# A change to a kernel

A Trainium2 kernel in raw Bass. Each change is traced through the code before it is run; then its result is given, and at the end why.

## The inputs

From the reference program:

~~~python
D_MODEL = 1024
BATCH = 1
SEQ = 256
DEPTH = 2
CHUNK = 64
N_A = DEPTH // 2
N_B = DEPTH - N_A
N_DENSE = (DEPTH + 1) // 2
N_MOE = DEPTH // 2
GMLP_CHUNK = 128
A_FFN = 6 * D_MODEL
A_HALF = A_FFN // 2
A_GROUPS = 8
A_GROUP_DIM = A_HALF // A_GROUPS
B_HEAD_DIM = 64
B_HEADS = D_MODEL // B_HEAD_DIM
Q_BLOCK = 128
D_FF = ((8 * D_MODEL // 3 + 255) // 256) * 256
N_EXPERTS = 8
TOP_K = 2
D_EXPERT = 7 * D_MODEL // 2
RMS_EPS = 1e-6
NEG_INF = -1e30
HEAD_DIM = 64
ROT_DIM = HEAD_DIM // 4
ROPE_THETA = 500000.0
DIL_GROUPS = ((128, 1), (512, 4), (2048, 16))
HEADS_PER_DIL_GROUP = 2
N_HEADS_A = len(DIL_GROUPS) * HEADS_PER_DIL_GROUP
N_HEADS_B = 6
N_HEADS_M = 4
MOBA_BLOCK = 256
MOBA_TOPK = 3
MOBA_Q_CHUNK = 32
N_MEM = 256
D_FF_2 = 4 * D_MODEL
N_BRANCH = 3
WIDTH_A = N_HEADS_A * HEAD_DIM
WIDTH_A_OUT = HEADS_PER_DIL_GROUP * HEAD_DIM
WIDTH_B = N_HEADS_B * HEAD_DIM
WIDTH_M = N_HEADS_M * HEAD_DIM
D_IN = 3 * WIDTH_A + 3 * WIDTH_B + WIDTH_M + N_BRANCH * D_MODEL
def setup_inputs(seed=0):
    out = dict(first_inputs(seed))
    for name, value in second_inputs(seed + 1).items():
        if name != "x":
            out[name + "_2"] = value
    return out
def setup_inputs(seed=0):
    import zlib
    import numpy as np
    out = dict(_drawn_inputs(seed))
    spreads = {}
    factors = {'a_v_norm_g': 3.173,
     'kv_norm_g': 8.0,
     'kv_b_f': 3.658,
     'k_norm_g': 3.925,
     'b_norm_g': 4.478,
     'q_norm_g': 8.0,
     'norm_mix_2': 3.945,
     'norm_mem_2': 8.0}
    for name, (base, spread) in spreads.items():
        noise = np.random.default_rng([zlib.crc32(name.encode()), seed]).standard_normal(out[name].shape)
        drawn = base * np.exp(spread * noise) if base else spread * noise
        out[name] = jnp.asarray(drawn.astype(out[name].dtype))
    for name, factor in factors.items():
        out[name] = (out[name] * factor).astype(out[name].dtype)
    return out
~~~

## The kernel

This version passes the check below. Parts that the changes do not touch are left out, as marked.

~~~python
from contextlib import ExitStack
import concourse.bass as bass
from concourse import mybir
F32 = mybir.dt.float32
F32R = mybir.dt.float32r
BF16 = mybir.dt.bfloat16
I32 = mybir.dt.int32
U32 = mybir.dt.uint32
ALU = mybir.AluOpType
ACT = mybir.ActivationFunctionType
AX = mybir.AxisListType
P = 128
S = 256
NT = S // P
D = 1024
KC = D // P
BANK = 512
# ... lines 18 to 27 left out
N_EXP = 8
D_EXP = 3584
NS = D_EXP // BANK
# ... lines 31 to 40 left out
UNIT = 2048
RING = 3
AHEAD = RING - 1
E_RAW = 7
C_ID, C_TRI, C_IOTA, C_ONES, C_COS = 0, 128, 256, 384, 640
# ... lines 46 to 99 left out
T_NUM, T_BANK, T_PREV = {}, {}, {}
def number_fills():
    last = [None, None]
    for where, keys in (("first", T_FIRST), ("layer", T_LAYER)):
        if where == "layer":
            last = [None, None]
        for n, k in enumerate(keys):
            bank = k[-1] % 2
# ... lines 108 to 134 left out
N_EU = len(EXPERT)
# ... lines 136 to 173 left out
def program(nc, x, mem, cst_d, masks_d, sml_d, gv_d, gfin_d, a_w_spatial, kv_f, m_w_router, w_first, w_expert,
            w_layer, out):
    ctx = ExitStack()
    with ctx:
        def sb(name, shape, dt=F32):
            return ctx.enter_context(nc.sbuf_tensor(name, shape, dt))
        def sem(name):
            return ctx.enter_context(nc.semaphore(name))
# ... lines 182 to 185 left out
        raw = sb("raw", [P, RING, UNIT])
        w_hi = sb("w_hi", [P, RING, UNIT], F32R)
        w_lo = sb("w_lo", [P, RING, UNIT], F32R)
# ... lines 189 to 193 left out
        t_lo = sb("t_lo", [P, KC, S], F32R)
# ... lines 195 to 218 left out
        iota8 = cst[:, C_IOTA:C_IOTA + N_EXP]
# ... lines 220 to 248 left out
        mif = slab(1, NT * 8, at=D + 48).rearrange("p (t n) -> p t n", t=NT)
        gw = slab(1, NT * 4, at=D + 64).rearrange("p (t n) -> p t n", t=NT)
        one1 = slab(1, NT * 8, at=D + 80).rearrange("p (t n) -> p t n", t=NT)
        chosen = slab(1, NT * 8, at=D + 96).rearrange("p (t n) -> p t n", t=NT)
        gate1 = slab(1, NT * 8, at=D + 112).rearrange("p (t n) -> p t n", t=NT)
        gate2 = slab(1, NT * 8, at=D + 128).rearrange("p (t n) -> p t n", t=NT)
        gates = slab(1, NT * 16, at=D + 144).rearrange("p (t n) -> p t n", t=NT)
        place = slab(1, NT * 16, at=D + 176).rearrange("p (t n) -> p t n", t=NT)
# ... lines 257 to 263 left out
        Y = ctx.enter_context(nc.psum_tensor("Y", [P, 4, BANK], F32))
        U = ctx.enter_context(nc.psum_tensor("U", [P, 2, BANK], F32))
        T = ctx.enter_context(nc.psum_tensor("T", [P, 2, BANK], F32))
        logit_bank = Y[:, 0:2, :].rearrange("p a n -> p (a n)")
        o_bank = T[:, :, :].rearrange("p a n -> p (a n)")
        p_sb = gu[:, :, :].rearrange("p a n -> p (a n)")
        pT_sb = pr[:, :, :].rearrange("p a n -> p (a n)")
        def pair(n):
            return [U[:, t, :] for t in range(NT)] if n % 2 == 0 else [Y[:, t, :] for t in range(NT)]
        side = [Y[:, NT + t, :] for t in range(NT)]
        def branch_banks(br):
            return {0: [Y[:, 0, :], Y[:, 1, :]], 2: [U[:, 0, :], U[:, 1, :]], 1: [Y[:, 2, :], Y[:, 3, :]]}[br]
        def gathered(e):
            slot = e % 3
            if slot == 2:
                return t_hi[:, :, SLOTS:2 * SLOTS], t_lo[:, :, SLOTS:2 * SLOTS]
# ... lines 280 to 291 stand in the diff
            return pair(1 if key[1] == 1 else 0)
        def gate_unit(b):
            return ("in", NQ + GATES[b // 2]), b % 2
        s_const = sem("s_const")
        s_x = [sem(f"s_x{t}") for t in range(NT)]
# ... lines 297 to 299 left out
        half_hi = sem("half_hi")
        half_lo = sem("half_lo")
        s_mask = sem("s_mask")
        s_wsp = sem("s_wsp")
        s_gv = sem("s_gv")
# ... lines 305 to 310 stand in the diff
        s_zero = sem("s_zero")
        s_bf = sem("s_bf")
        loaded = [sem(f"loaded{i}") for i in range(RING)]
        hi_ready = sem("hi_ready")
        lo_ready = sem("lo_ready")
# ... lines 316 to 357 left out
        r_exp = sem("r_exp")
# ... lines 359 to 364 left out
        e_used = sem("e_used")
# ... lines 366 to 368 left out
        e_glo = sem("e_glo")
# ... lines 370 to 377 left out
        e_y = sem("e_y")
# ... lines 379 to 415 left out
        def four_keys(g, half):
            part = kT if g < 2 else k_more
            return part[0:HD, 4 * (g % 2) + half:4 * (g % 2) + 4:2, :]
        def four_queries(g, half):
            return qz[0:HD, 4 * g + half:4 * g + 4:2, :]
        def turned_heads(name, g, half):
# ... lines 422 to 445 left out
        def _(sp):
# ... lines 447 to 449 left out
            half = slice(0, UNIT // 2)
            sp.dma_start(raw[:, 0, half], w_first[0, :, half]).then_inc(s_half, 16)
            half = slice(UNIT // 2, UNIT)
            sp.dma_start(raw[:, 0, half], w_first[0, :, half]).then_inc(loaded[0], 16)
            for u in range(1, N_FIRST):
                if u == 1:
                    sp.dma_start(h[:, 1, :], x[0, P:S, :]).then_inc(s_x[1], 16)
                if u >= RING:
                    sp.wait_ge(lo_ready, u + 1 - RING)
# ... lines 459 to 462 left out
            with sp.Fori(0, npass) as ps:
                base = sp.snap(ps * N_EU)
                for k in range(N_EU):
                    if k == E_RAW - RING:
                        sp.wait_ge(lo_ready, N_FIRST)
                    sp.wait_ge(e_lo, base + (k + 1))
# ... lines 469 to 474 left out
            for l in range(DEPTH):
                for u in range(N_FIRST, N_FIRST + N_LAYER):
# ... lines 477 to 479 left out
                    sp.wait_ge(lo_ready, l * N_LAYER + (u + 1 - RING))
# ... lines 481 to 503 left out
        def _(act):
            at = [0]
            def hi(u, l=None):
                s = unit_slot(u)
                n = LANDED[u]
                act.wait_ge(loaded[s], n if l is None else l * (N_LAYER // RING * 16) + n)
# ... lines 510 to 572 left out
            def split_hidden(key, chunks, l=None):
                buf = key[1] % 2
                for b in range(chunks // 2):
# ... lines 576 to 578 left out
                    act.activation(d.rearrange("p k n -> p (k n)"), T[:, T_BANK[k], :], ACT.Copy).then_inc(t_split, 1)
# ... lines 580 to 605 left out
            def pT_copy(i, l):
                act.wait_ge(p_turned, item_no(i, l))
                act.activation(pT_sb[:, 0:BANK], U[:, 0, :], ACT.Copy).then_inc(pT_a, 1)
# ... lines 609 to 611 left out
            for n, (landed, signal) in enumerate(((s_half, half_hi), (loaded[0], hi_ready))):
                half = slice(n * UNIT // 2, (n + 1) * UNIT // 2)
                act.wait_ge(landed, 16)
                act.activation(w_hi[:, 0, half], raw[:, 0, half], ACT.Copy).then_inc(signal, 1)
# ... lines 616 to 623 left out
            def spatial():
                for j in range(1, NT * A_GROUPS, 2):
                    t, g = j // A_GROUPS, j % A_GROUPS
                    act.wait_ge(t_filled, filled(("sp", j)))
                    act.activation(v_a[:, t, g * A_GD:(g + 1) * A_GD], T[:, T_BANK["sp", j], 0:A_GD], ACT.Identity,
# ... lines 629 to 691 left out
            for t in range(NT):
                act.activation(xr_hi[:, t, :], h[:, t, :], ACT.Copy, scale=late("M", t)).then_inc(xr_rounded, 1)
            act.wait_ge(r_diff, 1)
            act.activation(gw[:, :, 1:2], gw[:, :, 0:1], ACT.Exp).then_inc(r_exp, 1)
            act.activation(sd[:, 0:1], gw[:, 0, 0:1], ACT.Silu)
            act.wait_ge(unit_used, N_FIRST)
            act.sem_inc(e_used, RING)
            def gather_hi(m, f, half, n):
                act.wait_ge(e_gath, n)
                dest = gathered(2 * m + half)[0]
                for i in range(2):
                    k = 2 * f + i
                    last = act.activation(dest[:, k, :], turned_gather(m, f, i, half), ACT.Copy,
                                          scale=sml[:, G_M + k:G_M + k + 1])
                last.then_inc(e_ghi, 1)
            def output():
                for n in range(2):
                    last = act.activation(ye_hi[:, n * BANK:(n + 1) * BANK], Y[:, n, :], ACT.Copy)
                last.then_inc(e_yhi, 1)
            npass = act.alloc_register("npass")
            with act.Fori(0, npass) as ps:
                gath0 = act.snap(ps * (2 * N_EXP))
                glo0 = act.snap(ps * (4 * N_EXP))
                base = act.snap(ps * N_EU)
                ld = act.snap(ps * (N_EU // E_RAW * 16))
                step0 = act.snap(ps * N_STEP)
                k = 0
                def e_hi_next():
                    nonlocal k
                    s = unit_slot(k)
                    act.wait_ge(e_loaded[k % E_RAW], ld + (k // E_RAW + 1) * 16)
                    act.wait_ge(e_used, base + (k + 1))
                    act.activation(w_hi[:, s, :], e_raw(k), ACT.Copy).then_inc(e_hi, 1)
                    k += 1
# ... lines 726 to 740 stand in the diff
                        e_ahead(EU["up", g, 0])
# ... lines 742 to 747 stand in the diff
                    act.activation(gu[:, 0, :], U[:, 0, :], ACT.Silu).then_inc(e_silu, 1)
                    if g >= 1:
                        e_ahead(EU["dn", g - 1, 1])
# ... lines 751 to 756 stand in the diff
                            gather_hi(m, f, half, gath0 + (4 * m + f + 1))
                e_ahead(N_EU)
                act.wait_ge(r_done, 1)
                act.reg_load(npass, npass_i[0:1, 0:1])
            passes = act.value_load(npass_i[0:1, 0:1], min_val=1, max_val=2)
            act.wait_ge(e_used, passes * N_EU + RING)
            output()
            for l in range(DEPTH):
# ... lines 765 to 798 left out
                act.activation(t_hi[:, 0:4, P:S], T[:, 0, :].rearrange("p (k n) -> p k n", k=4), ACT.Copy).then_inc(t_split, 1)
                act.wait_ge(t_filled, filled(("oT2", 3), l))
                act.activation(t_hi[:, 4:6, P:S], T[:, 1, 0:S].rearrange("p (k n) -> p k n", k=2), ACT.Copy).then_inc(t_split, 1)
# ... lines 802 to 807 left out
                root("U", NT, l)
                mlp("mu", "md", NU, 4, 2, ACT.Relu, "U", l)
# ... lines 810 to 814 left out
        def _(dve):
            at = [0]
            steps = [0]
            def order(ins):
                steps[0] += 1
                ins.then_inc(v_step, 1)
                dve.wait_ge(v_step, steps[0])
# ... lines 822 to 830 left out
            def square_sums(src, scratch):
                for t in range(NT):
                    last = dve.scalar_tensor_tensor(scratch(t), src[:, t, :], 1.0, src[:, t, :], ALU.mult, ALU.mult,
                                                    accum_out=ss[:, t:t + 1])
                order(last)
# ... lines 836 to 838 left out
            def row_factors(key, l=None):
                dve.tensor_scalar(var[:, 0:NT], ss[:, 0:NT], 1.0 / D, EPS, ALU.mult, ALU.add).then_inc(n_var, 1)
# ... lines 841 to 844 left out
            def inverse(n, key, l=None):
                dve.wait_ge(n_sd, norm_no(key, l))
                order(refine(n, rs[:, 0:n]))
            def refine(n, dest, start=0):
                c = slice(start, start + n)
                order(dve.reciprocal(rs[:, c], sd[:, c]))
                order(dve.tensor_tensor(sd[:, c], rs[:, c], rs[:, c], ALU.mult))
                order(dve.tensor_tensor(sd[:, c], sd[:, c], var[:, c], ALU.mult))
                order(dve.tensor_scalar(sd[:, c], sd[:, c], -0.5, 1.5, ALU.mult, ALU.add))
                return dve.tensor_tensor(dest, rs[:, c], sd[:, c], ALU.mult)
            def split_rows(name, hi_d, lo_d, gain, l=None, groups=4, start=0):
                for g in range(start, groups):
# ... lines 857 to 859 left out
                    if gain is None:
                        last = dve.tensor_tensor(lo_d[:, k0:k0 + 4, tok], T[:, b, :].rearrange("p (k n) -> p k n", k=4),
                                                 hi_d[:, k0:k0 + 4, tok].bitcast(F32), ALU.subtract)
                    else:
                        for i in range(4):
                            last = dve.scalar_tensor_tensor(lo_d[:, k0 + i, tok], T[:, b, i * P:(i + 1) * P],
                                                            gain[:, k0 + i:k0 + i + 1], hi_d[:, k0 + i, tok].bitcast(F32),
                                                            ALU.mult, ALU.subtract)
# ... lines 868 to 928 left out
            def softmax(items, beside, finish, l=None):
                for i in range(-1, len(items)):
                    if i >= 0:
                        n = sum(len(o[1]) for o in items[i][1]) * P
                        dve.wait_ge(p_turned, item_no(i, l))
                        dve.tensor_copy(pT_sb[:, BANK:n], U[:, 1, 0:n - BANK]).then_inc(pT_v, 1)
# ... lines 935 to 952 left out
            dve.memset(t_lo[:, 4:8, :].bitcast(F32), 0.0).then_inc(s_warm, 1)
            dve.wait_ge(s_const, 32)
            split_rows("nA", x_hi, x_lo, gains(G_A), groups=2)
            for n, (rounded, signal) in enumerate(((half_hi, half_lo), (hi_ready, lo_ready))):
                half = slice(n * UNIT // 2, (n + 1) * UNIT // 2)
# ... lines 958 to 967 left out
            for c in range(NA):
                ahead(("av", c, 1))
                if c == 3:
                    for i in range(2):
                        dve.wait_ge(t_filled, filled(("wsT", i)))
                        dve.tensor_copy(wsT[:, 4 * i:4 * i + 4, :].rearrange("p g n -> p (g n)"),
                                        T[:, T_BANK["wsT", i], :]).then_inc(t_done, 1)
# ... lines 975 to 993 left out
            dve.tensor_scalar(var[:, 0:NT], ss[:, :], 1.0 / A_HALF, EPS, ALU.mult, ALU.add).then_inc(n_var, 1)
            inverse(NT, "V")
            for t in range(NT):
                dve.tensor_scalar(wsr[:, t, :, :].rearrange("p g i -> p (g i)"), wsT[:, :, :].rearrange("p g i -> p (g i)"),
                                  rs[:, t:t + 1], None, ALU.mult).then_inc(v_ready, 1)
            ahead(("au", 0, 1))
            for j in range(0, NT * A_GROUPS, 2):
                t, g = j // A_GROUPS, j % A_GROUPS
                dve.wait_ge(t_filled, filled(("sp", j)))
                dve.tensor_scalar(v_a[:, t, g * A_GD:(g + 1) * A_GD], T[:, T_BANK["sp", j], 0:A_GD],
                                  sml[:, G_BT + g:G_BT + g + 1], None, ALU.add).then_inc(sp_v, 1)
# ... lines 1005 to 1025 left out
            def head_norm(rows, key, after):
                for t in range(NT):
                    order(dve.tensor_tensor(sq_t[:, t, :], rows[:, t, :], rows[:, t, :], ALU.mult))
                    last = dve.tensor_reduce(var[:, t * HEADS:(t + 1) * HEADS],
                                             sq_t[:, t, :].rearrange("p (o d) -> p o d", d=HD), AX.X, ALU.add)
                order(last)
                dve.tensor_scalar(var[:, :], var[:, :], 1.0 / HD, EPS, ALU.mult, ALU.add).then_inc(n_var, 1)
                ahead(after)
                inverse(2 * HEADS, key)
                for t in range(NT):
                    r3 = rows[:, t, :].rearrange("p (o d) -> p o d", d=HD)
                    last = dve.tensor_tensor(r3, r3, rs[:, t * HEADS:(t + 1) * HEADS].unsqueeze(2).to_broadcast([P, HEADS, HD]),
                                             ALU.mult)
                last.then_inc(v_ready, 1)
            ahead(("kv", 0, 1))
            split_rows("nB", t_hi, t_lo, gains(G_B), groups=2)
            ahead(("kv", 1, 0))
            split_rows("nB", t_hi, t_lo, gains(G_B), start=2)
            ahead(("kv", 1, 1))
            dve.wait_ge(t_filled, filled(("fT", 0)))
            order(dve.tensor_copy(fe[0:HEADS, :], T[0:HEADS, 0, S:2 * S]))
            dve.tensor_tensor(fz[0:HEADS, :], T[0:HEADS, 0, 0:S], fe[0:HEADS, :], ALU.mult).then_inc(t_done, 1)
            dve.wait_ge(t_done, filled(("fT", 0)))
            order(dve.tensor_scalar(fz[0:HEADS, :], fz[0:HEADS, :], sml[0:HEADS, G_BF:G_BF + 1], None, ALU.add))
            order(dve.tensor_scalar(fe[0:HEADS, :], fz[0:HEADS, :], -1.0, None, ALU.mult))
            dve.tensor_tensor(fa[0:HEADS, :], fe[0:HEADS, :], fz[0:HEADS, :], ALU.min).then_inc(f_z, 1)
            dve.wait_ge(s_wr, 16)
            order(dve.tensor_copy(wr2[:, :, 0:N_EXP], wr))
# ... lines 1054 to 1056 left out
            dve.tensor_scalar(fa[0:HEADS, :], fe[0:HEADS, :], 1.0, None, ALU.add).then_inc(f_z, 1)
# ... lines 1058 to 1060 left out
            order(dve.scalar_tensor_tensor(fa[0:HEADS, :], fz[0:HEADS, :], 0.0, fe[0:HEADS, :], ALU.min, ALU.subtract))
            dve.tensor_tensor_scan(ncum[0:HEADS, :], ones2[0:HEADS, :], fa[0:HEADS, :], 0.0, ALU.mult, ALU.subtract).then_inc(ncum_ready, 1)
            def even_heads(name, dest, g, gain):
                dve.wait_ge(t_filled, filled((name, g)))
                dve.tensor_scalar(dest(g, 0), turned_heads(name, g, 0), gain[0:HD, :], None, ALU.mult).then_inc(t_done, 1)
# ... lines 1066 to 1082 left out
            def output_gate(t):
                dve.tensor_tensor(xr[:, t, :], xr[:, t, :], gate_t[:, t, :], ALU.mult).then_inc(xr_ready, 1)
# ... lines 1085 to 1114 left out
            order(dve.tensor_copy(lg, U[:, :, N_EXP:2 * N_EXP]))
            order(dve.tensor_tensor(lg, U[:, :, 0:N_EXP], lg, ALU.add))
            for t in range(NT):
                last = dve.max(mx8[:, t, :], lg[:, t, :])
            order(last)
            for t in range(NT):
                last = dve.max_index(mi8[:, t, :], mx8[:, t, :], lg[:, t, :])
            order(last)
            order(dve.tensor_copy(mif, mi8))
            for t in range(NT):
                last = dve.tensor_scalar(one1[:, t, :], iota8, mif[:, t, 0:1], None, ALU.is_equal)
            order(last)
            for t in range(NT):
                last = dve.scalar_tensor_tensor(chosen[:, t, :], iota8, mif[:, t, 1:2], one1[:, t, :], ALU.is_equal, ALU.add)
            last.then_inc(r_chosen, 1)
            for t in range(NT):
                last = dve.scalar_tensor_tensor(gw[:, t, 0:1], mx8[:, t, 1:2], mx8[:, t, 0:1], late("M", t),
                                                ALU.subtract, ALU.mult)
            last.then_inc(r_diff, 1)
            def dispatch(m):
                for t in range(NT):
                    for half in range(2):
                        e = 2 * m + half
# ... lines 1138 to 1164 stand in the diff
                dve.wait_ge(e_ghi, n)
                rounded, dest = gathered(2 * m + half)
                for i in range(2):
                    k = 2 * f + i
                    last = dve.scalar_tensor_tensor(dest[:, k, :], turned_gather(m, f, i, half),
                                                    sml[:, G_M + k:G_M + k + 1], rounded[:, k, :].bitcast(F32),
                                                    ALU.mult, ALU.subtract)
                last.then_inc(e_glo, 1)
            def output_lo(n):
                dve.wait_ge(e_yhi, n)
                for b in range(2):
                    c = slice(b * BANK, (b + 1) * BANK)
                    last = dve.tensor_tensor(ye_lo[:, c], Y[:, b, :], ye_hi[:, c].bitcast(F32), ALU.subtract)
                last.then_inc(e_y, 1)
            def add_gated(e, j, bank):
                hs = h[:, j // 2, j % 2 * BANK:(j % 2 + 1) * BANK]
                return dve.scalar_tensor_tensor(hs, bank, gates[:, j // 2, e:e + 1], hs, ALU.mult, ALU.add)
# ... lines 1182 to 1184 left out
            in_loop = [Y[:, 2, :], Y[:, 3, :], Y[:, 2, :], Y[:, 3, :]]
            with dve.Fori(0, npass) as ps:
                n0 = dve.snap(ps * N_EXP)
                base = dve.snap(ps * N_EU)
                step0 = dve.snap(ps * N_STEP)
                gath0 = dve.snap(ps * (4 * N_EXP))
                scat0 = dve.snap(ps * (N_EXP * E_SCAT))
                k = 0
                def e_lo_next():
                    nonlocal k
                    s = unit_slot(k)
                    dve.wait_ge(e_hi, base + (k + 1))
                    dve.tensor_tensor(w_lo[:, s, :], e_raw(k), w_hi[:, s, :].bitcast(F32), ALU.subtract).then_inc(e_lo, 1)
                    k += 1
# ... lines 1199 to 1211 stand in the diff
                        e_ahead(EU["up", g, 0])
                        output_lo(n0 + (e + 1))
# ... lines 1214 to 1219 stand in the diff
                        e_ahead(EU["dn", g - 1, 1])
                    dve.wait_ge(e_thi, step0 + (g + 1))
# ... lines 1222 to 1227 stand in the diff
                    if s == 3:
                        dve.wait_ge(e_turn, n0 + (e + 1))
                        dve.tensor_copy(comb, Y[:, 2, 0:S]).then_inc(e_comb, 1)
                    for f in FILLS[s] if e % 2 == 1 and e + 1 < N_EXP else ():
                        m = (e + 1) // 2
                        for half in range(2):
                            gather_lo(m, f, half, gath0 + gathered_no(m, f, 1))
                e_ahead(N_EU)
                order_pass = dve.tensor_scalar(place[:, :, 0:N_EXP], place[:, :, 0:N_EXP], -float(SLOTS), None, ALU.add)
                order_pass.then_inc(e_pass, 1)
                dve.wait_ge(e_pass, ps + 1)
                dispatch(0)
            output_lo(npass * N_EXP + 1)
            for l in range(DEPTH):
# ... lines 1242 to 1250 left out
                def add_last(t):
                    if l > 0:
                        return add_tile(t)
                    add_gated(N_EXP - 1, 2 * t, Y[:, 2 * t, :])
                    return add_gated(N_EXP - 1, 2 * t + 1, Y[:, 2 * t + 1, :])
# ... lines 1256 to 1267 left out
                split_rows("nMem", t_hi, t_lo, layer_gain(l, 1), l, groups=2)
                ahead(("in", 2, 1), l)
                split_rows("nMem", t_hi, t_lo, layer_gain(l, 1), l, start=2)
# ... lines 1271 to 1274 left out
                for t in range(NT):
# ... lines 1276 to 1281 left out
                    for f, (a, b) in enumerate(((x1, cs), (x2, sn), (x2, cs), (x1, sn))):
                        last = dve.tensor_tensor(rot[:, f], a, b, ALU.mult)
                    order(last)
                    dve.tensor_tensor(x1, rot[:, 0], rot[:, 1], ALU.subtract)
                    last = dve.tensor_tensor(x2, rot[:, 2], rot[:, 3], ALU.add)
                    if t == 0:
                        order(last)
# ... lines 1289 to 1294 left out
                for g in range(4):
                    dve.wait_ge(t_filled, filled(("qT2", g), l))
                    for half in range(2):
                        r = slice(half * HD, (half + 1) * HD)
                        last = dve.tensor_scalar(qz[r, 4 * g + half:4 * g + 4:2, :],
                                                 T[r, T_BANK["qT2", g], :].rearrange("p (k n) -> p k n", k=2),
                                                 HD ** -0.5, None, ALU.mult)
                    last.then_inc(t_done, 1)
                ahead_gate(1)
                for g in range(4):
                    dve.wait_ge(t_filled, filled(("kT2", g), l))
                    dve.tensor_copy(kT[:, 2 * g:2 * g + 2, :].rearrange("p k n -> p (k n)"),
                                    T[:, T_BANK["kT2", g], :]).then_inc(t_done, 1)
# ... lines 1308 to 1311 left out
                for g, n in ((2, 4), (3, 2)):
                    dve.wait_ge(t_split, split(("oT2", g), l))
                    k = slice(4 * (g - 2), 4 * (g - 2) + n)
                    dve.tensor_tensor(t_lo[:, k, P:S], T[:, g % 2, 0:n * P].rearrange("p (k n) -> p k n", k=n),
                                      t_hi[:, k, P:S].bitcast(F32), ALU.subtract).then_inc(t_done, 1)
                def gate_branch(br, t, src):
                    for n in range(2):
                        gs = gat[:, t, br * D + n * BANK:br * D + (n + 1) * BANK]
                        last = dve.tensor_tensor(gs, gs, src(t, n), ALU.mult)
# ... lines 1321 to 1327 left out
                def two_branches(t):
                    dve.wait_ge(branch, pj_no(2, t, l))
                    order(dve.tensor_tensor(xr[:, t, :], gat[:, t, 0:D], gat[:, t, 2 * D:3 * D], ALU.add))
                def all_branches(t):
                    branch_sums(1, t)
                    dve.wait_ge(branch, pj_no(1, t, l))
                    dve.tensor_tensor(xr[:, t, :], xr[:, t, :], gat[:, t, D:2 * D], ALU.add).then_inc(xr_ready, 1)
# ... lines 1335 to 1354 left out
            for t in range(NT):
# ... lines 1356 to 1362 left out
                dve.tensor_scalar(var[:, one], ss[:, one], 1.0 / D, EPS, ALU.mult, ALU.add).then_inc(n_var, 1)
# ... lines 1364 to 1367 left out
                dve.scalar_tensor_tensor(xr[:, t, :], h[:, t, :], rs[:, one], gfin, ALU.mult, ALU.mult).then_inc(xr_ready, 1)
        @block.tensor
        def _(pe):
# ... lines 1371 to 1467 left out
            def fill(key, l=None):
# ... lines 1469 to 1471 left out
                return T[:, T_BANK[key], :]
            def turn_rows(name, rows, l=None, groups=4, start=0):
                for g in range(start, groups):
                    bank = fill((name, g), l)
                    t, k0, tok = token_tile(g)
                    for i in range(4):
                        c = (k0 + i) * P
                        last = pe.transpose(bank[:, i * P:(i + 1) * P], rows[:, t, c:c + P], ident)
                    last.then_inc(t_filled, 1)
            def turn_hidden(key, chunks, l=None):
                pe.wait_ge(hid_ready, hid(key, l))
                for b in range(chunks // 2):
                    k = (*key, b) if chunks == 4 else key
                    bank = fill(k, l)
                    for i in range(2):
                        for t in range(NT):
                            c = (2 * b + i) * P
                            last = pe.transpose(bank[:, i * S + t * P:i * S + (t + 1) * P], pr[:, t, c:c + P], ident)
# ... lines 1490 to 1494 left out
            def mlp(name, dname, n_chunks, chunks, per, between, l=None, moved=None):
                def downs(c, units):
                    last_fill = (name, c, chunks // 2 - 1) if chunks == 4 else (name, c)
                    pe.wait_ge(t_done, filled(last_fill, l))
                    for i in units:
                        sl = slice(4 * (c % 2) + 2 * i, 4 * (c % 2) + 2 * i + 2)
                        key = (dname, c, i) if per == 2 else (dname, c)
                        down(key, t_hi[:, sl, :], t_lo[:, sl, :], c == 0 and i == 0, False, l)
# ... lines 1503 to 1523 left out
                down_last_two([(dname, m, i) if per == 2 else (dname, m) for m, i in last_two],
                              [(t_hi[:, k:k + 2, :], t_lo[:, k:k + 2, :]) for k in k0], between, l)
            def spatial():
                for j in range(NT * A_GROUPS):
                    t, g = j // A_GROUPS, j % A_GROUPS
                    pe.wait_ge(v_ready, t + 1)
                    if j < 2:
                        bank = fill(("sp", j))
                    else:
                        pe.wait_ge((sp_v, sp_a)[j % 2], j // 2)
                        bank = T[:, T_BANK["sp", j], :]
                    pe.matmul(bank[:, 0:A_GD], wsr[:, t, g, :], v_a[:, t, g * A_GD:(g + 1) * A_GD], start=True, stop=True)\
                        .then_inc(t_filled, 1)
            def turn_o0(chunks, l=None):
                pe.wait_ge(*((xr_ready, xr_no("O0")) if l is None else (o_done, o_no(0, l))))
                for c in range(chunks):
                    last = pe.transpose(Y[:, c // 4, c % 4 * P:(c % 4 + 1) * P], xr[:, 0, c * P:(c + 1) * P], ident)
                last.then_inc(o0_turned, 1)
            def softmax(items, value, beside, l=None):
# ... lines 1543 to 1562 left out
                for i in range(len(items)):
# ... lines 1564 to 1566 left out
                    for j in range(n):
                        last = pe.transpose(U[:, j // 4, j % 4 * P:(j % 4 + 1) * P], p_sb[:, j * P:(j + 1) * P], ident)
# ... lines 1569 to 1576 left out
                    if i >= 1 and items[i - 1][0] != t:
                        pe.wait_ge(o_done, o_no(t - 1, l))
                    j = 0
                    for o, tiles in outs:
                        for m, tile in enumerate(tiles):
                            last = pe.matmul(o_bank[:, o * HD:(o + 1) * HD], pT_sb[:, j * P:(j + 1) * P], value(tile),
# ... lines 1583 to 1591 stand in the diff
            x_rows = lambda t: pe.wait_ge(s_x[t], 16)
            turn_first("nA", h, x_rows)
            keep_warm(18)
            for c in range(NA):
                if c == 0:
                    up_moved(("av", 0), pair(0), "nA", h, x_rows)
                else:
                    project(("av", c), c, x_hi, x_lo)
                if c == 2:
                    pe.wait_ge(s_wsp, 16)
                    for i in range(2):
                        bank = fill(("wsT", i))
                        for q in range(4):
                            last = pe.transpose(bank[:, q * P:(q + 1) * P], ws[:, 4 * i + q, :], ident)
# ... lines 1606 to 1609 left out
            def forget_rows():
                pe.wait_ge(f_wf, 1)
                bank = fill(("fT", 0))
                for kc in range(KC):
                    w_f = [wf2[:, kc, n * HEADS:(n + 1) * HEADS] for n in range(2)]
                    for n, (w, part) in enumerate(((w_f[0], x_hi), (w_f[0], x_lo), (w_f[1], x_hi))):
                        last = pe.matmul(bank[0:HEADS, 0:S], w, part[:, kc, :],
# ... lines 1617 to 1619 left out
                for t in range(NT):
                    last = pe.matmul(bank[0:HEADS, S + t * P:S + (t + 1) * P], ones[:, 0:HEADS], diag[:, t, :], start=True, stop=True)
                last.then_inc(t_filled, 1)
            def turn_heads(name, rows, groups):
                for g in groups:
# ... lines 1625 to 1627 left out
                    bank = fill((name, g))
                    for i in range(2):
                        for t in range(NT):
                            c = (2 * g + i) * P
                            last = pe.transpose(bank[:, i * S + t * P:i * S + (t + 1) * P], rows[:, t, c:c + P], ident)
                    last.then_inc(t_filled, 1)
            for n in range(4):
                if n == 0:
                    up_moved(QKVG[0], pair(0), "nKV", h, h_tile("F"))
                else:
# ... lines 1638 to 1642 left out
                    for hf in range(2):
                        up_unit(QKVG[n], hf, pair(n), *((x_hi, x_lo) if QKVG[n][0] == "kv" else (t_hi, t_lo)))
# ... lines 1645 to 1667 left out
            def beside1(i):
                for n in BESIDE1[i + 1]:
                    u, t = n // NT, n % NT
                    beside_half(("bi", 2 + u // 2), u % 2, t, t_hi, t_lo, signal=bi_tile0 if n == 6 else None)
            softmax(ITEMS1, lambda tile: v_t[:, tile[2], tile[3][1] * HD:(tile[3][1] + 1) * HD], beside1)
            pe.wait_ge(o0_done, o0_no())
            o_tile = lambda t: pe.wait_ge(xr_ready, xr_no("O"))
            out_moved("bo", "oT", xr, o_tile, lambda: turn_first("nM", h, h_tile("B")), beside_first=True)
            pe.wait_ge(r_wr, 1)
            for t in range(NT):
# ... lines 1678 to 1702 stand in the diff
                t, n = j // 2, j % 2
                c = slice(n * BANK, (n + 1) * BANK)
                pe.matmul(bank, comb[:, t * P:(t + 1) * P], ye_hi[:, c], start=True, stop=False)
                pe.matmul(bank, comb[:, t * P:(t + 1) * P], ye_lo[:, c], start=False, stop=True).then_inc(e_scat, 1)
            npass = pe.alloc_register("npass")
            with pe.Fori(0, npass) as ps:
                disp0 = pe.snap(ps * (N_EXP // 2))
                n0 = pe.snap(ps * N_EXP)
                base = pe.snap(ps * N_EU)
                step0 = pe.snap(ps * N_STEP)
                gath0 = pe.snap(ps * (4 * N_EXP))
# ... lines 1714 to 1731 stand in the diff
                            w = slice(q * BANK, (q + 1) * BANK)
                            last = products(U[:, j // 2, :], g_hi[:, kc, :], g_lo[:, kc, :], w_hi[:, r, w], w_lo[:, r, w],
                                            kc == 0, kc == KC - 1)
                        last.then_inc(e_used, 1)
                def e_down(g, units):
# ... lines 1737 to 1744 stand in the diff
                        r = unit_slot(k)
                        pe.wait_ge(e_lo, base + (k + 1 + E_RAW))
                        for q in range(2):
                            c = 4 * (g % 2) + 2 * i + q
                            for n in range(2):
                                w = slice(q * D + n * BANK, q * D + (n + 1) * BANK)
                                last = products(Y[:, n, :], t_hi[:, c, 0:SLOTS], t_lo[:, c, 0:SLOTS], w_hi[:, r, w], w_lo[:, r, w],
                                                s == 0 and i == 0 and q == 0, s == NS - 1 and i == 1 and q == 1)
                        last.then_inc(e_used, 1)
                for g in range(N_STEP):
                    e, s = g // NS, g % NS
                    e_up(g)
                    if g >= 1:
# ... lines 1758 to 1763 stand in the diff
                                pe.wait_ge(e_add, scat0 + (e * E_SCAT + j - 1))
                            put_back(j, Y[:, 2 + j % 2, :])
                    if s == 3:
                        pe.wait_ge(e_add, scat0 + (e * E_SCAT + 4))
                        for t in range(NT):
                            c = slice(e % 2 * SLOTS, (e % 2 + 1) * SLOTS)
                            last = pe.transpose(Y[:, 2, t * P:(t + 1) * P], disp[e // 2 % 2][:, t, c].bitcast(F32), ident)
                        last.then_inc(e_turn, 1)
                    for f in FILLS[s] if e % 2 == 1 and e + 1 < N_EXP else ():
                        m = (e + 1) // 2
                        if f == 0:
                            pe.wait_ge(e_disp, disp0 + (m + 1))
                        elif f == 1:
                            pe.wait_ge(e_comb, n0 + (e + 2))
# ... lines 1778 to 1783 stand in the diff
                    last.then_inc(e_tf, 1)
                    if g >= 1:
                        e_down(g - 1, (1,))
                e_down(N_STEP - 1, (0, 1))
                pe.wait_ge(r_done, 1)
                pe.reg_load(npass, npass_i[0:1, 0:1])
            passes = pe.value_load(npass_i[0:1, 0:1], min_val=1, max_val=2)
            pe.wait_ge(e_y, passes * N_EXP + 1)
            pe.wait_ge(e_comb, passes * N_EXP + 1)
            pe.wait_ge(e_glo, passes * (4 * N_EXP))
            for j in range(E_SCAT):
                put_back(j, Y[:, j, :])
            for l in range(DEPTH):
# ... lines 1797 to 1807 left out
                project(("mk", 0), NQ, t_hi, t_lo, l)
                def gates(b):
# ... lines 1810 to 1817 left out
                gates(0)
# ... lines 1819 to 1823 left out
                for name, cols in (("qT2", q_at), ("kT2", k_at)):
                    for g in range(4):
                        bank = fill((name, g), l)
                        for i in range(2):
                            rows, c = cols[2 * g + i]
                            for t in range(NT):
                                last = pe.transpose(bank[:, i * S + t * P:i * S + (t + 1) * P], rows[:, t, c:c + P], ident)
                        last.then_inc(t_filled, 1)
                    gates(1 if name == "qT2" else 2)
# ... lines 1833 to 1840 left out
                for g, n in ((2, 4), (3, 2)):
                    bank = fill(("oT2", g), l)
                    for i in range(n):
                        c = (4 * (g - 2) + i) * P
                        last = pe.transpose(bank[:, i * P:(i + 1) * P], xr[:, 1, c:c + P], ident)
                    last.then_inc(t_filled, 1)
                gates_half(2 * (2 * NG) - 1)
                y_rows = lambda t, l=l: pe.wait_ge(xr_ready, xr_no(("Y0", "Y")[t], l))
                def branch_part(kc, t):
# ... lines 1850 to 1858 left out
                    for n in range(2):
                        w = slice(q * D + n * BANK, q * D + (n + 1) * BANK)
                        last = products(branch_banks(br)[n], t_hi[:, kc, tok], t_lo[:, kc, tok], w_hi[:, s, w], w_lo[:, s, w],
# ... lines 1862 to 1876 left out
                out_moved("wo", "yT", xr, y_rows, lambda l=l: turn_first("nU", h, h_tile("U", l), l), l)
# ... lines 1878 to 1880 left out
                mlp("mu", "md", NU, 4, 2, next_layer, l, moved=("nU", h, h_tile("U", l)))
# ... lines 1882 to 1958 left out
~~~

## The check

Each version is built for the chip and then run in the instruction-level simulator with its race detector on. The run must end, and the outputs must be finite and agree with the reference within bounds. A version can fail by a data race, a semaphore race, a deadlock, NaN or inf, wrong values, a read of memory that it has not written, or a refusal by the build. The simulator fills memory that was never written with NaN and refuses most reads of bytes that still belong to an earlier tile. The race detector takes semaphore waits and drains, with what follows from them, as order. Queue order serves between TensorE's matmuls and transposes, except in the row-tile case below; on another engine it does not order a compute instruction's write after an earlier compute instruction's read, whatever the distance. It also counts as data races, when nothing orders them, two engines on one PSUM bank and 32-partition quadrant, reads included; two matmuls from different row tiles of one tiling mode into one bank and quadrant; and two Pool instructions in which different Q7 cores both read or both write the same 16 partitions, the cores being counted from each operand's start partition. A wait on an engine's compute instruction covers its earlier compute instructions. Most reads of SBUF or PSUM bytes last written under another tensor's name are refused, padding included.

## Change 1, to the kernel above

~~~diff
--- before.py
+++ after.py
@@ -280,12 +280,16 @@
             tok = slice(slot * SLOTS, (slot + 1) * SLOTS)
             return x_hi[:, :, tok], x_lo[:, :, tok]
         def gather_bank(m, f):
-            return Y[:, 3 - (f if m == 0 else f % 2), :]
+            if m == 0 and f >= 2:
+                return T[:, 3 - f, :]
+            return Y[:, 3 - f % 2, :]
         def turned_gather(m, f, i, half):
             c = i * 2 * SLOTS + half * SLOTS
             return gather_bank(m, f)[:, c:c + SLOTS]
         def gathered_no(m, f, half):
-            return half * 4 + f + 1 if m == 0 else 8 * m + 2 * f + half + 1
+            if m == 0:
+                return 8 - f if half else f + 1
+            return 8 * m + 2 * f + half + 1
         def expert_tokens_no(e):
             return 4 * (e + 1) if e < 2 else 8 * (e // 2) + 8
         def hid_banks(key):
@@ -305,6 +309,7 @@
         s_wf = sem("s_wf")
         s_wr = sem("s_wr")
         xr_rounded = sem("xr_rounded")
+        g_step = sem("g_step")
         xr_split = sem("xr_split")
         s_mem = sem("s_mem")
         s_gfin = sem("s_gfin")
@@ -726,15 +731,13 @@
                 def e_ahead(n):
                     while k < min(n + AHEAD + 1, N_EU):
                         e_hi_next()
-                act.wait_ge(e_used, base + RING)
-                output()
                 e_hi_next()
                 for f in range(4):
                     gather_hi(0, f, 0, gath0 + (f + 1))
-                e_ahead(-1)
-                for f in range(4):
-                    act.wait_ge(e_glo, glo0 + gathered_no(0, f, 0))
-                    gather_hi(0, f, 1, gath0 + (f + 1))
+                def second_expert(fills):
+                    for f in fills:
+                        act.wait_ge(e_glo, glo0 + gathered_no(0, f, 0))
+                        gather_hi(0, f, 1, gath0 + (f + 1))
                 for g in range(N_STEP):
                     e, s = g // NS, g % NS
                     if s == 1 and e >= 1:
@@ -742,6 +745,8 @@
                         act.wait_ge(e_used, base + (EU["dn", g - 2, 1] + 1 + RING))
                         output()
                     e_ahead(EU["up", g, 3])
+                    if g == 0:
+                        second_expert((3, 2))
                     act.wait_ge(e_used, base + (EU["up", g, 3] + 1 + RING))
                     if g >= 1:
                         act.wait_ge(e_hid, step0 + g)
@@ -751,6 +756,10 @@
                     act.wait_ge(e_tf, step0 + (g + 1))
                     act.activation(t_hi[:, 4 * (g % 2):4 * (g % 2) + 4, 0:SLOTS],
                                    T[:, g % 2, :].rearrange("p (k n) -> p k n", k=4), ACT.Copy).then_inc(e_thi, 1)
+                    if g == 0:
+                        second_expert((1, 0))
+                        act.wait_ge(e_used, base + RING)
+                        output()
                     for f in FILLS[s] if e % 2 == 1 and e + 1 < N_EXP else ():
                         m = (e + 1) // 2
                         for half in range(2):
@@ -1138,27 +1147,35 @@
                         last = dve.tensor_scalar(disp[m % 2][:, t, half * SLOTS:(half + 1) * SLOTS], iota,
                                                  place[:, t, e:e + 1], None, ALU.is_equal)
                 last.then_inc(e_disp, 1)
-            for t in range(NT):
+            def row_remainder(t):
                 dve.wait_ge(xr_rounded, t + 1)
                 dve.scalar_tensor_tensor(xr_lo[:, t, :], h[:, t, :], late("M", t), xr_hi[:, t, :].bitcast(F32),
                                          ALU.mult, ALU.subtract).then_inc(xr_split, 1)
+            row_remainder(0)
             dve.wait_ge(r_chosen, 1)
             dve.wait_ge(r_place, 1)
+            order(dve.scalar_tensor_tensor(place[:, :, 0:N_EXP], U[:, :, 16:16 + N_EXP], 1.0, chosen, ALU.add, ALU.mult))
+            order(dve.tensor_scalar(place[:, :, 0:N_EXP], place[:, :, 0:N_EXP], -1.0, None, ALU.add))
+            dispatch(0)
+            row_remainder(1)
             order(dve.tensor_reduce(most[:, 0:1], U[:, 0, 32:32 + N_EXP], AX.X, ALU.max))
             order(dve.tensor_scalar(most[:, 1:2], most[:, 0:1], SLOTS + 0.5, 1.0, ALU.is_gt, ALU.add))
             dve.tensor_copy(npass_i[:, :], most[:, 1:2]).then_inc(r_done, 1)
-            order(dve.scalar_tensor_tensor(place[:, :, 0:N_EXP], U[:, :, 16:16 + N_EXP], 1.0, chosen, ALU.add, ALU.mult))
-            order(dve.tensor_scalar(place[:, :, 0:N_EXP], place[:, :, 0:N_EXP], -1.0, None, ALU.add))
-            dispatch(0)
-            dve.wait_ge(r_exp, 1)
-            order(dve.tensor_scalar(gw[:, :, 2:3], gw[:, :, 1:2], 1.0, None, ALU.add))
-            order(dve.reciprocal(gw[:, :, 2:3], gw[:, :, 2:3]))
-            order(dve.tensor_tensor(gw[:, :, 3:4], gw[:, :, 1:2], gw[:, :, 2:3], ALU.mult))
-            for t in range(NT):
-                dve.tensor_scalar(gate1[:, t, :], iota8, mif[:, t, 0:1], gw[:, t, 2:3], ALU.is_equal, ALU.mult)
-                last = dve.tensor_scalar(gate2[:, t, :], iota8, mif[:, t, 1:2], gw[:, t, 3:4], ALU.is_equal, ALU.mult)
-            order(last)
-            order(dve.tensor_tensor(gates[:, :, 0:N_EXP], gate1, gate2, ALU.add))
+            def gate_table(g0):
+                dve.wait_ge(r_exp, 1)
+                dve.tensor_scalar(gw[:, :, 2:3], gw[:, :, 1:2], 1.0, None, ALU.add).then_inc(g_step, 1)
+                dve.wait_ge(g_step, g0 + 1)
+                dve.reciprocal(gw[:, :, 2:3], gw[:, :, 2:3]).then_inc(g_step, 1)
+                dve.wait_ge(g_step, g0 + 2)
+                dve.tensor_tensor(gw[:, :, 3:4], gw[:, :, 1:2], gw[:, :, 2:3], ALU.mult).then_inc(g_step, 1)
+                dve.wait_ge(g_step, g0 + 3)
+                for t in range(NT):
+                    dve.tensor_scalar(gate1[:, t, :], iota8, mif[:, t, 0:1], gw[:, t, 2:3], ALU.is_equal, ALU.mult)
+                    last = dve.tensor_scalar(gate2[:, t, :], iota8, mif[:, t, 1:2], gw[:, t, 3:4], ALU.is_equal, ALU.mult)
+                last.then_inc(g_step, 1)
+                dve.wait_ge(g_step, g0 + 4)
+                dve.tensor_tensor(gates[:, :, 0:N_EXP], gate1, gate2, ALU.add).then_inc(g_step, 1)
+                dve.wait_ge(g_step, g0 + 5)
             dve.wait_ge(r_done, 1)
             npass = dve.value_load(npass_i[0:1, 0:1], min_val=1, max_val=2)
             def gather_lo(m, f, half, n):
@@ -1199,13 +1216,12 @@
                 def e_ahead(n):
                     while k < min(n + AHEAD + 1, N_EU):
                         e_lo_next()
-                output_lo(n0 + 1)
                 e_lo_next()
                 for f in range(4):
                     gather_lo(0, f, 0, gath0 + gathered_no(0, f, 0))
-                e_ahead(-1)
-                for f in range(4):
-                    gather_lo(0, f, 1, gath0 + gathered_no(0, f, 1))
+                def second_expert(fills):
+                    for f in fills:
+                        gather_lo(0, f, 1, gath0 + gathered_no(0, f, 1))
                 for g in range(N_STEP):
                     e, s = g // NS, g % NS
                     if s == 1 and e >= 1:
@@ -1214,6 +1230,8 @@
                     if s == 0 and e % 2 == 1 and e + 1 < N_EXP:
                         dispatch((e + 1) // 2)
                     e_ahead(EU["up", g, 3])
+                    if g == 0:
+                        second_expert((3, 2))
                     dve.wait_ge(e_silu, step0 + (g + 1))
                     dve.tensor_tensor(pr[:, 0, :], gu[:, 0, :], U[:, 1, :], ALU.mult).then_inc(e_hid, 1)
                     if g >= 1:
@@ -1222,6 +1240,10 @@
                     sl = slice(4 * (g % 2), 4 * (g % 2) + 4)
                     dve.tensor_tensor(t_lo[:, sl, 0:SLOTS], T[:, g % 2, :].rearrange("p (k n) -> p k n", k=4),
                                       t_hi[:, sl, 0:SLOTS].bitcast(F32), ALU.subtract).then_inc(e_tlo, 1)
+                    if g == 0:
+                        second_expert((1, 0))
+                        output_lo(n0 + 1)
+                        gate_table(ps * 5)
                     if s in (1, 2):
                         for j in (2 * s - 2, 2 * s - 1):
                             put_back((e - 1) % N_EXP, j, scat0 + (e * E_SCAT + j + 1), in_loop)
@@ -1583,9 +1605,9 @@
                                              start=m == 0, stop=m == len(tiles) - 1)
                             j += 1
                     last.then_inc(pv_done, 1)
-            def keep_warm(n):
+            def keep_warm(n, bank=U[:, 0, :]):
                 for i in range(n):
-                    pe.matmul(U[:, 0, :], t_lo[:, 6, 0:P], t_lo[:, 4:6, :].rearrange("p k n -> p (k n)"), start=True, stop=True)
+                    pe.matmul(bank, t_lo[:, 6, 0:P], t_lo[:, 4:6, :].rearrange("p k n -> p (k n)"), start=True, stop=True)
             pe.wait_ge(s_warm, 1)
             keep_warm(9)
             pe.wait_ge(s_const, 32)
@@ -1678,25 +1700,31 @@
                 if t == 1:
                     h_tile("B")(1)
                     turn_rows("nM", h, start=2)
+                    keep_warm(12, Y[:, 2, :])
                 pe.wait_ge(t_done, filled(("nM", 2 * t + 1)))
                 for n, part in enumerate((x_hi, x_lo)):
                     for kc in range(KC):
                         last = pe.matmul(U[:, t, 0:2 * N_EXP], part[:, kc, t * P:(t + 1) * P], wr2[:, kc, :],
                                          start=n == 0 and kc == 0, stop=n == 1 and kc == KC - 1)
             last.then_inc(r_logits, 1)
+            keep_warm(9, Y[:, 2, :])
             pe.wait_ge(r_chosen, 1)
             pe.matmul(U[:, 0, 16:16 + N_EXP], tri, chosen[:, 0, :], start=True, stop=True)
             pe.matmul(U[:, 1, 16:16 + N_EXP], ones, chosen[:, 0, :], start=True, stop=False)
             pe.matmul(U[:, 1, 16:16 + N_EXP], tri, chosen[:, 1, :], start=False, stop=True)
             pe.matmul(U[:, 0, 32:32 + N_EXP], ones, chosen[:, 0, :], start=True, stop=False)
             pe.matmul(U[:, 0, 32:32 + N_EXP], ones, chosen[:, 1, :], start=False, stop=True).then_inc(r_place, 1)
-            pe.wait_ge(xr_split, NT)
+            keep_warm(6, Y[:, 2, :])
+            pe.wait_ge(xr_rounded, NT)
+            pe.wait_ge(xr_split, 1)
             def gather(m, f):
                 for i in range(2):
                     bank = gather_bank(m, f)[:, i * 2 * SLOTS:(i + 1) * 2 * SLOTS]
                     c = slice((2 * f + i) * P, (2 * f + i + 1) * P)
                     for t in range(NT):
                         pe.matmul(bank, xr_hi[:, t, c], disp[m % 2][:, t, :], start=t == 0, stop=False)
+                        if (m, f, i, t) == (0, 0, 0, 1):
+                            pe.wait_ge(xr_split, NT)
                         last = pe.matmul(bank, xr_lo[:, t, c], disp[m % 2][:, t, :], start=False, stop=t == NT - 1)
                 last.then_inc(e_gath, 1)
             def put_back(j, bank):
@@ -1714,18 +1742,18 @@
                 scat0 = pe.snap(ps * (N_EXP * E_SCAT))
                 pe.wait_ge(e_disp, disp0 + 1)
                 for f in range(4):
-                    if f == 2:
-                        pe.wait_ge(e_y, n0 + 1)
                     gather(0, f)
                 def e_up(g):
                     if g >= 1:
                         pe.wait_ge(e_hid, step0 + g)
-                    if g % NS == 0:
+                    if g % NS == 0 and g > 0:
                         pe.wait_ge(e_glo, gath0 + expert_tokens_no(g // NS))
                     g_hi, g_lo = gathered(g // NS)
                     for j in range(4):
                         k = EU["up", g, j]
                         r = unit_slot(k)
+                        if g == 0 and j < 2:
+                            pe.wait_ge(e_glo, gath0 + 2 * (j + 1))
                         pe.wait_ge(e_lo, base + (k + 1 + E_RAW))
                         for q in range(4):
                             kc = 4 * (j % 2) + q
@@ -1737,8 +1765,6 @@
                     e, s = g // NS, g % NS
                     if s == 0 and 0 in units:
                         pe.wait_ge(e_y, n0 + (e + 1))
-                        if e == 0:
-                            pe.wait_ge(e_glo, gath0 + expert_tokens_no(1))
                     pe.wait_ge(e_tlo, step0 + (g + 1))
                     for i in units:
                         k = EU["dn", g, i]
@@ -1758,6 +1784,8 @@
                         e_down(g - 1, (0,))
                     if s == 1:
                         pe.wait_ge(e_comb, n0 + (e + 1))
+                        if e == 0:
+                            pe.wait_ge(e_glo, gath0 + gathered_no(0, 0, 1))
                     if s in (1, 2):
                         for j in (2 * s - 2, 2 * s - 1):
                             if s == 2:
@@ -1778,6 +1806,8 @@
                         else:
                             pe.wait_ge(e_glo, gath0 + gathered_no(m, f - 2, 1))
                         gather(m, f)
+                    if g < 2:
+                        pe.wait_ge(e_glo, gath0 + gathered_no(0, 3 - g, 1))
                     pe.wait_ge(e_hid, step0 + (g + 1))
                     for q in range(4):
                         last = pe.transpose(T[:, g % 2, q * P:(q + 1) * P], pr[:, 0, q * P:(q + 1) * P], ident)
~~~

### Trace

1. The hunks in order.
- `gather_bank`, `gathered_no`: pair m=0 uses Y3, Y2, T1, T0 instead of Y3, Y2, Y1, Y0. Second-half numbers become 8-f.
- New semaphore `g_step`.
- ACT: the opening `output()` and second-expert rounding move into step g=0, in order 3,2,1,0. `e_ahead(-1)` goes.
- DVE before the loop: `row_remainder(0)`, then `place`, `dispatch(0)`, `row_remainder(1)`, then `most`/`npass_i`. The gate table becomes a function using `g_step`.
- DVE loop: the same move of second-expert remainders, `output_lo` and `gate_table(ps * 5)`.
- PE: `keep_warm` takes a bank and runs 12, 9 and 6 times on Y2. `xr_rounded` and split `xr_split` waits appear. The `e_y` wait before f=2 goes. `e_glo` waits are split for `e_up(0)`, dropped from `e_down`, and added before the put-back and before the transposes of g=0 and g=1.

2. Numbering of m=0. DVE calls `gather_lo` half 0 for f=0..3, giving `e_glo` 1,2,3,4, then f=3,2 giving 5,6, then f=1,0 giving 7,8. `8 - f` gives 5,6,7,8 for f=3,2,1,0. ACT increments `e_ghi` in the same order, and `gather_lo` waits for that same number. For m=1, f=0, half 0 the formula gives 9, so no gap appears. A pass totals 32 = 4*N_EXP, which matches `glo0` and `gath0`.

3. Can ACT and DVE read one bank together? ACT half 0 of f is followed by DVE waiting `e_ghi` >= f+1. ACT half 1 waits `e_glo` >= f+1, so DVE has left that bank. DVE half 1 waits for 8-f. On T0: ACT (4), DVE (`e_glo` 4), ACT (`e_ghi` 5), DVE (`e_glo` 5). Every handoff has a semaphore.

4. T banks at gather time, pass 1. The last T users are the nM fills. PE waits `t_done, filled(("nM", 2 * t + 1))` for t=1 before the logits; that covers group 3 and all earlier ones. DVE takes those remainders after ACT's rounded part. In pass 2, `e_down(N_STEP - 1, (0, 1))` waits `e_tlo` at step0+56, after both DVE and ACT reads of T0 and T1. Free in both cases.

5. T banks when the transposes overwrite them. g=0 writes T0, which held f=3; the new wait is `gathered_no(0, 3, 1)` = 5, the last read of T0. g=1 writes T1, which held f=2; the wait is 6. Index and bank agree. g=2 onward comes later on PE.

6. Y2 and Y3. The next writer is the put-back at g=1: j=0 to Y2, j=1 to Y3. The new line waits `gathered_no(0, 0, 1)` = 8, so f=1 (7) and f=0 (8) are both read. This replaces the removed `expert_tokens_no(1)` wait in `e_down`. In pass 2, `gather(0, 0)` writes Y3 after `e_disp`, issued by DVE's closing `dispatch(0)`, behind its comb copy and additions.

7. Y0 and Y1. Does dropping the `e_y` wait before f=2 expose them? The gathers no longer write them. The first writer is `e_down(0, (0,))` at g=1, which waits `e_y` >= n0+1; DVE raises it in `output_lo(n0 + 1)` after `e_yhi`. In pass 2 they keep expert 7's sums until then. ACT's overwrite of `ye_hi` follows `e_used` >= base+RING, hence all earlier put-backs. The put-back at g=1 reads `ye_hi`/`ye_lo` after `e_down(0, (0,))` has waited on `e_y`.

8. First expert's tokens. Unit j=0 reads kc 0..3, made by f=0,1, and waits 2. Unit j=1 reads kc 4..7, made by f=2,3, and waits 4. j=2,3 reuse them. Expert 1 starts at g=7 with wait 8, which is complete. Its slot, `x_hi` columns 128:256, is written after `e_gath`, which follows the logit reads and, in pass 2, expert 7's reads.

9. Deadlock at g=0. `e_ahead(3)` carries ACT and DVE to k=5. k=5 needs `e_used` base+6, three units finished by PE: j=0..2. These need `e_glo` 2 and 4 and splits k=0..2. The former is produced before `e_ahead`; k=2 needs only the initial RING credit. k=3, 4 and 5 then free up in turn. ACT's `second_expert((3, 2))` precedes its wait for base+7, and DVE's precedes `e_silu`. PE's wait for 5 before the transposes is therefore met.

10. End of g=0. ACT after `e_thi` needs `e_glo` 2 and 1, already present, and `e_used` base+RING, long exceeded. DVE after `e_tlo` needs `e_ghi` 7 and 8, `e_yhi` and `r_exp`. None waits on PE's g=1. PE at g=1 waits `e_y`, `e_comb` and `e_glo` 8, all of them ahead of it. No cycle is found.

11. Router reordering. `place` reads U at 16:24 and `most` reads U0 at 32:40 after `row_remainder(1)`. Could PE overwrite U0 first? `e_up(0)` waits `e_glo` gath0+2, raised by DVE after `r_done`, so the read is covered. The warm-up matmuls write Y2, not U. `dispatch(0)` reads `place` after `order`.

12. Remainders. `gather(0, 0)` starts after `xr_rounded` >= 2 and `xr_split` >= 1. The t=1 remainder product is preceded by `wait_ge(xr_split, NT)` through the tuple test at i=0, t=1. Later products follow on PE. DVE reaches `row_remainder(1)` without needing PE beyond `r_place`.

13. Warm-up operands. `t_lo[:, 4:6, :]` is 512 columns and `t_lo[:, 6, 0:P]` is 128, legal and one bank; the outputs are thrown away by a start=True gather into Y2. Next printed writers of `t_lo` are DVE at g=0 after `e_thi`, itself after PE's `e_tf`. Are earlier Y2 readers finished? `h_tile("B")(1)` and `xr_no("O")` come first; the exact readers of the side banks stand in omitted lines. PE's later put-backs are ordered separately.

14. Gate table. In pass 1 it reads `gw` and `mif`, whose slab offsets D+48 to D+72 are clear of `gates` (D+144) and `place` (D+176). In the loop `v_step` could not count, but `g_step` runs g0+1..g0+5 with g0 = 5*ps and exactly five increments. The `last` increment covers the earlier tensor_scalars. First use of `gates` is the put-back at g=1, after the table. In pass 2 the inputs `gw[:, :, 1:2]` and `mif` are unchanged, so the values repeat.

15. Does pass 2 rewrite `gates` unsafely after reads? Queue order on DVE does not suffice; the Trainium skill (the VectorE page) asks for a semaphore for same-engine data hazards of the read-after-write kind, and the check also wants one for write after read. Expert 7's turn additions raise `e_add`; PE waits for them before `e_turn`, and DVE waits on `e_turn` at s=3. That chain closes it. `gw` and `gate1`/`gate2` are closed by the previous g0+5 wait.

16. Weighing. No fault is established. The riskiest new access is the g=0 transpose over T0 while gathered tokens still lie there; the wait on `gathered_no(0, 3 - g, 1)` closes it. Residual doubt lies in the unseen readers of Y2 before the warm-up matmuls and unseen slab overlaps. The forecast is a pass.

Verdict before the run: it passes the check (chance of passing: 87 in 100).

### Result

The version passed the check. It also gave the right result on a Trainium2 chip.

## Why change 1 passed

A near version failed with a data race:

~~~text
RaceCondition: Single-core race (core 0)
READ(xr_r) without proper synchronization with prior op WRITE(xr_r) which is Activation instruction #325, but this READ is only synchronized with Activation instructions through #324.
Prior Instruction I-2525 : ACT Activation out=[dt.float32r@xr_r_set+1024:[[2048, 128], [1, 1024]]] in=[dt.float32@h_set+1024:[[2048, 128], [1, 1024]], 0, dt.float32@rsn_set+7:[[14, 128], [1, 1]], 0] func=ActivationFunctionType.Copy  update:S[xr_rounded]++1
[cut]
~~~

From that version to this one:

~~~diff
--- before.py
+++ after.py
@@ -1716,4 +1716,5 @@
             pe.matmul(U[:, 0, 32:32 + N_EXP], ones, chosen[:, 1, :], start=False, stop=True).then_inc(r_place, 1)
             keep_warm(6, Y[:, 2, :])
+            pe.wait_ge(xr_rounded, NT)
             pe.wait_ge(xr_split, 1)
             def gather(m, f):
~~~

The easiest place to break is the loosened entry to the gathers. Before the change, `pe.wait_ge(xr_split, NT)` stood ahead of every gather. DVE raises `xr_split` for row tile t only after `dve.wait_ge(xr_rounded, t + 1)`, so that one wait covered both halves of `xr_hi` and both of `xr_lo`.

Now, of the `xr_split` waits, only `pe.wait_ge(xr_split, 1)` comes first, and `pe.wait_ge(xr_split, NT)` sits after the t=1 product that reads `xr_hi[:, 1, c]`. It protects the `xr_lo` read that follows, not that product. The added `pe.wait_ge(xr_rounded, NT)` orders ACT's rounding of tile 1 before it.

The near version lacks exactly that line. Its message names Activation #325, writing `xr_r_set+1024`, which is tile 1, with `update:S[xr_rounded]++1`, and says the reader is synchronized only through #324. That fits `xr_split` at 1, which implies `xr_rounded` at 1. The reader is not named; it is likely the t=1 product of `gather(0, 0)`.

The rule comes from the message and the check: a read of what another engine wrote needs a wait that covers the write. The Trainium skill likewise says that engines synchronize only through semaphores.

The other moved reads keep theirs: `e_glo` 5 and 6 free T0 and T1 for the transposes, and 8 frees Y2 and Y3 for the put-backs.

The trace in hindsight. Step 12 settles the pair that the near version broke: `xr_rounded` at 2 before `gather(0, 0)`, and `xr_split` at NT before the tile 1 remainder. It does not say that the late `xr_split` wait alone would leave the tile 1 rounded product open. Steps 2, 5 and 6 settle the moved banks. Recounted, the second-half numbers are 5, 6, 7, 8 for f=3, 2, 1, 0, and `g_step` rises five per pass. Step 13 left the earlier readers of Y2 to omitted lines, and step 9's unit numbers assume an `EU` order that is not printed. The simulator pass settles both for the checker. The chip run shows a right result.

To carry over. When one wait on a derived product (here `xr_split`, raised after `xr_rounded`) is split so that work starts earlier, list each operand that it covered indirectly, and check that the first read of each still has a wait reaching its writer.
